# A change to a kernel

A Trainium2 kernel in Tile. Each change is traced through the code before it is run; then its result is given, and at the end why.

## The inputs

From the reference program:

~~~python
D_MODEL = 1024
BATCH = 1
SEQ = 1024
DEPTH = 1
CHUNK = 64
Q_BLOCK = 128
POOL_WIDTH = D_MODEL // 2
POOL_WINDOWS = (2, 4, 8, 16)
N_POOL_GROUPS = len(POOL_WINDOWS)
POOL_GROUP = POOL_WIDTH // N_POOL_GROUPS
SB_HEAD_DIM = 64
SB_HEADS = (D_MODEL // 2) // SB_HEAD_DIM
SB_WIDTH = SB_HEADS * SB_HEAD_DIM
IN_WIDTH = POOL_WIDTH + 3 * SB_WIDTH
N_BRANCHES = 2
D_FF = 4 * D_MODEL
RMS_EPS = 1e-6
kernel_name = "hybrid_pool_stickbreak_block"
_drawn_inputs = setup_inputs
def setup_inputs(seed: int = 0) -> dict:
    key = jax.random.key(seed)
    ks = jax.random.split(key, 20)
    f32 = jnp.float32
    nrm = lambda k, shape, fan_in: jax.random.normal(k, shape, f32) * (fan_in ** -0.5)
    gain = lambda k, n: 1.0 + 0.02 * jax.random.normal(k, (n,), f32)
    return {
        "x": jax.random.normal(ks[0], (BATCH, SEQ, D_MODEL), f32),
        "g_pre_mix": gain(ks[1], D_MODEL),
        "w_in": nrm(ks[2], (D_MODEL, IN_WIDTH), D_MODEL),
        "w_pool_mix": nrm(ks[3], (N_POOL_GROUPS, POOL_GROUP, POOL_GROUP), POOL_GROUP),
        "pool_scale": gain(ks[4], POOL_WIDTH),
        "w_br_pool": nrm(ks[5], (POOL_WIDTH, D_MODEL), POOL_WIDTH),
        "w_br_sb": nrm(ks[6], (SB_WIDTH, D_MODEL), SB_WIDTH),
        "w_gate": nrm(ks[7], (D_MODEL, N_BRANCHES * D_MODEL), D_MODEL),
        "b_gate": 0.01 * jax.random.normal(ks[8], (N_BRANCHES * D_MODEL,), f32),
        "w_out": nrm(ks[9], (D_MODEL, D_MODEL), D_MODEL),
        "g_post_mix": gain(ks[10], D_MODEL),
        "g_pre_mlp": gain(ks[11], D_MODEL),
        "w_up": nrm(ks[12], (D_MODEL, D_FF), D_MODEL),
        "w_down": nrm(ks[13], (D_FF, D_MODEL), D_FF),
        "g_post_mlp": gain(ks[14], D_MODEL),
    }
def setup_inputs(seed=0):
    import zlib
    import numpy as np
    out = dict(_drawn_inputs(seed))
    spreads = {}
    factors = {'g_pre_mix': 3.071,
     'pool_scale': 13.29,
     'b_gate': 23.428,
     'g_post_mix': 10.557,
     'g_pre_mlp': 37.414,
     'g_post_mlp': 60.537}
    for name, (base, spread) in spreads.items():
        noise = np.random.default_rng([zlib.crc32(name.encode()), seed]).standard_normal(out[name].shape)
        drawn = base * np.exp(spread * noise) if base else spread * noise
        out[name] = __import__('jax').numpy.asarray(drawn.astype(out[name].dtype))
    for name, factor in factors.items():
        out[name] = (out[name] * factor).astype(out[name].dtype)
    return out
~~~

## The kernel

This version passes the check below. Lines that stand in the diff are not repeated here, as marked.

~~~python
import concourse.bass as bass
import concourse.tile as tile
from concourse import mybir
F32 = mybir.dt.float32
F32R = mybir.dt.float32r
BF16 = mybir.dt.bfloat16
AF = mybir.ActivationFunctionType
ALU = mybir.AluOpType
PSUM = bass.MemoryType.PSUM
DRAM = bass.MemoryType.DRAM
P = 128
H = 512
NK = 8
EPS = 1e-6
TABLES = "natural_log_exp_and_others"
N_U, N_QK, N_V, N_G, N_BR, N_OUT, N_UP, N_DN = 4, 8, 4, 16, 8, 8, 32, 32
O_U = 0
O_QK = O_U + N_U
O_V = O_QK + N_QK
O_G = O_V + N_V
O_BR = O_G + N_G
O_OUT = O_BR + N_BR
O_UP = O_OUT + N_OUT
O_DN = O_UP + N_UP
N_W = O_DN + N_DN
V_PRE_MIX, V_POST_MIX, V_PRE_MLP, V_POST_MLP, V_PSC, V_BG, N_VEC = 0, 8, 16, 24, 32, 36, 52
class Block:
    def __init__(self, tc, x, w, wmix, vec, eye, eyeb, maskb, rcnt, out):
        self.tc, self.nc = tc, tc.nc
        self.x, self.w, self.wmix, self.vec, self.out = x, w, wmix, vec, out
        self.consts = (eye, eyeb, maskb, rcnt)
# ... lines 32 to 37 stand in the diff
        nc.sync.dma_start(raw, self.w[g])
        hi = self.wp.tile([P, 1024], F32R, name="whi", tag="whi", bufs=3)
        lo = self.wp.tile([P, 1024], F32R, name="wlo", tag="wlo", bufs=3)
        nc.scalar.copy(hi, raw)
        nc.vector.tensor_sub(lo, raw, hi.bitcast(F32))
        self.prepped[key] = (hi, lo)
    def weights(self, key, ahead=1):
        i = self.order_at[key]
        while self.next_prep <= min(i + ahead, len(self.order) - 1):
            k, g = self.order[self.next_prep]
            self.prep(k, g)
            self.next_prep += 1
        return self.prepped[key]
    def set_order(self, order):
        self.order = order
        self.order_at = {k: i for i, (k, _) in enumerate(order)}
        assert len(self.order_at) == len(order)
    def mm3(self, ps, terms, first=True, last=True):
        nc = self.nc
        n = len(terms)
        for i, (wh, wl, rh, rl) in enumerate(terms):
# ... lines 59 to 78 stand in the diff
        else:
            nc.scalar.activation(y, ms, AF.Ln, bias=self.eps)
        nc.scalar.activation(y, y, AF.Exp, scale=-0.5)
        nc.vector.scalar_tensor_tensor(out=b, in0=ms, scalar=EPS, in1=y, op0=ALU.add, op1=ALU.mult)
        nc.vector.tensor_mul(b, b, y)
        nc.vector.scalar_tensor_tensor(out=y, in0=b, scalar=-3.0, in1=y, op0=ALU.add, op1=ALU.mult)
        return y
# ... lines 86 to 92 stand in the diff
    def build(self):
# ... lines 94 to 115 stand in the diff
                    order.append((f, O_QK + 2 * f[1] + (f[0] == "k")))
        order += [(("br", e), O_BR + e) for e in range(8)]
        order += [(("out", hf, e), O_OUT + e) for hf in range(2) for e in range(8)]
        for c in range(4):
            if c == 0:
                order += [(("up", c, f, hf), O_UP + 8 * c + f) for hf in range(2) for f in range(8)]
            else:
                order += [(("up", c, f), O_UP + 8 * c + f) for f in range(8)]
            if c == 3:
                order += [(("dn", c, e, hf), O_DN + 8 * c + e) for hf in range(2) for e in range(8)]
            else:
                order += [(("dn", c, e), O_DN + 8 * c + e) for e in range(8)]
        self.set_order(order)
        cp = tc.alloc_tile_pool(name="const", bufs=1, side="left")
        self.wp = tc.alloc_tile_pool(name="weights", bufs=1, side="left")
        self.big = tc.alloc_tile_pool(name="big", bufs=1, side="left")
        dp = tc.alloc_tile_pool(name="scratch", bufs=1, space=DRAM)
        self.gscr = [dp.tile([P, 1024], F32, name=f"gscr{i}") for i in range(16)]
        self.yscr = [dp.tile([P, 1024], F32, name=f"yscr{i}") for i in range(4)]
        self.xscr = [[dp.tile([P, H], F32, name=f"xscr{h}_{e}") for e in range(8)] for h in range(2)]
        nc.scalar.preload_act_table_set(TABLES)
        self.ones = cp.tile([P, P], F32, name="ones")
        nc.vector.memset(self.ones, 1.0 / 1024.0)
        self.one1 = cp.tile([P, 1], F32, name="one1")
        nc.vector.memset(self.one1, 1.0)
        self.eps = cp.tile([P, 1], F32, name="eps")
        nc.vector.memset(self.eps, EPS)
        self.vt = cp.tile([P, N_VEC], F32, name="vt")
        nc.gpsimd.dma_start(self.vt, self.vec)
        self.gn = cp.tile([P, 32], F32, name="gn")
        nc.vector.tensor_scalar(out=self.gn, in0=self.vt[:, 0:32], scalar1=-0.5, scalar2=None, op0=ALU.mult)
        self.eye = cp.tile([P, P], F32, name="eye")
# ... lines 148 to 154 stand in the diff
        self.phase_mlp()
        for p in (self.big, self.wp, cp, dp):
# ... lines 157 to 247 stand in the diff
                s = self.qp.tile([P, 1024], F32R, name=f"qs{2 * p + i}", tag="qs", bufs=3)
                for a in (0, 64):
# ... lines 250 to 295 stand in the diff
        p, j = h // 2, h % 2
        q, qs, k = self.qk[("q", p)][j], self.qk[("qs", p)][j], self.qk[("k", p)][j]
        w = (i + 1) * P
        z = self.zps.tile([P, 1024], F32, name="z", tag="z", bufs=2)
        pieces = [(0, max(256, min(H, w)))]
        if w > H:
            pieces.append((H, max(256, w - H)))
        tt = slice(i * P, i * P + P)
        for c, n in pieces:
            last = c + n >= w
            nc.tensor.matmul(z[:, c : c + n], q[:, tt], k[:, c : c + n], start=True, stop=False)
            nc.tensor.matmul(z[:, c : c + n], qs[:, tt], k[:, c : c + n], start=False, stop=not last)
            if last:
                nc.tensor.matmul(z[:, w - P : w], self.eyeb, self.maskb, start=False, stop=True)
        tl = self.tp.tile([P, 1024], F32, name="T", tag="T", bufs=4)
        t, zz = tl[:, :w], z[:, :w]
        nc.scalar.activation(t, zz, AF.Abs)
        nc.scalar.activation(t, t, AF.Exp, scale=-1.0)
        nc.scalar.activation(t, t, AF.Ln, bias=1.0)
        nc.vector.scalar_tensor_tensor(out=t, in0=zz, scalar=0.0, in1=t, op0=ALU.max, op1=ALU.add)
        tr = tl[:, w - 1 :: -1]
        nc.vector.tensor_tensor_scan(tr, self.one1.to_broadcast([P, w]), tr, 0.0, ALU.mult, ALU.add)
        nc.vector.tensor_sub(t, zz, t)
        self.last_exp = nc.scalar.activation(t, t, AF.Exp)
        return tl
    def att_out(self, h, g, a):
        nc = self.nc
        o = self.zps.tile([P, 256], F32, name="o", tag="o", bufs=1)
        hd = (h % 4) * P
        for m in range(g + 1):
            diag = m == g
            at = self.zps.tile([P, H], F32, name="at", tag="at", bufs=1)
            hi = self.tp.tile([P, H], F32R, name="ahi", tag="ahi", bufs=2)
            lo = self.tp.tile([P, H], F32R, name="alo", tag="alo", bufs=2)
            for b, (s, tt) in enumerate(((2 * m + 1, 0), (2 * m + 1, 1), (2 * m, 0), (2 * m, 1))):
# ... lines 331 to 336 stand in the diff
                nc.gpsimd.memset(lo[:, 0:P].bitcast(F32), 0.0)
            nc.scalar.copy(hi[:, c0:], at[:, c0:])
            nc.vector.tensor_sub(lo[:, c0:], at[:, c0:], hi[:, c0:].bitcast(F32))
            for s, c in ((2 * m + 1, 0), (2 * m, 256)):
                v = self.v[(h // 4, s)].rearrange("p h x -> p (h x)")[:, hd : hd + P]
                nc.tensor.matmul(o, v, hi[:, c : c + 256], start=m == 0 and c == 0, stop=False)
                nc.tensor.matmul(o, v, lo[:, c : c + 256], start=False, stop=diag and c == 256)
        b = 64 * (h % 2)
# ... lines 345 to 389 stand in the diff
            nc.sync.dma_start(r, self.yscr[g])
            yh.append(pp.tile([P, 1024], F32R, name=f"yh{g}"))
            yl.append(pp.tile([P, 1024], F32R, name=f"yl{g}"))
            nc.scalar.copy(yh[g], r)
            nc.vector.tensor_sub(yl[g], r, yh[g].bitcast(F32))
        for p in range(4):
            oh.append(pp.tile([P, 1024], F32R, name=f"oh{p}"))
            ol.append(pp.tile([P, 1024], F32R, name=f"ol{p}"))
            nc.scalar.copy(oh[p], self.oT[p])
            nc.vector.tensor_sub(ol[p], self.oT[p], oh[p].bitcast(F32))
        mg = []
        for h in range(2):
            hi = self.big.tile([P, NK, H], F32R, name=f"mg_hi{h}", tag=f"big_hi{h}")
            lo = self.big.tile([P, NK, H], F32R, name=f"mg_lo{h}", tag=f"big_lo{h}")
            mg.append((hi, lo))
        after = self.last_exp
        for e in range(8):
            gates = []
            for i in (e, 8 + e):
                gt = pp.tile([P, 1024], F32, name="gate", tag="gate", bufs=4)
                nc.sync.dma_start(gt, self.gscr[i])
                with tc.issue_after(after.ins):
                    after = nc.scalar.activation(gt, gt, AF.Sigmoid, bias=self.vt[:, V_BG + i : V_BG + i + 1])
                gates.append(gt)
            wh, wl = self.weights(("br", e))
            for h in range(2):
                c = slice(h * H, h * H + H)
                ts = []
                for b, (xh, xl) in enumerate(((yh, yl), (oh, ol))):
                    d = self.ps.tile([P, H], F32, name="dbr", tag="d")
                    k0 = 4 * b
                    self.mm3(
                        d,
                        [
                            (wh[:, (k0 + k) * P : (k0 + k + 1) * P], wl[:, (k0 + k) * P : (k0 + k + 1) * P],
                             xh[k][:, c], xl[k][:, c])
                            for k in range(4)
                        ],
                    )
                    t = pp.tile([P, H], F32, name=f"t{b}", bufs=2)
                    nc.vector.tensor_mul(t, gates[b][:, c], d)
                    ts.append(t)
                nc.vector.tensor_add(ts[0], ts[0], ts[1])
                hi, lo = mg[h]
                nc.scalar.copy(hi[:, e, :], ts[0])
                nc.vector.tensor_sub(lo[:, e, :], ts[0], hi[:, e, :].bitcast(F32))
        with tc.issue_after(after.ins):
            self.table_inst = nc.scalar.preload_act_table_set(TABLES).ins
        pp.release()
        self.op.release()
        self.hp = tc.alloc_tile_pool(name="h2", bufs=1, side="right", reuse_waits="tile")
        ch = tc.alloc_tile_pool(name="chain", bufs=1, side="right", reuse_waits="tile")
        self.h2 = []
# ... lines 443 to 495 stand in the diff
            nc.vector.tensor_mul(r, r, r)
            nc.vector.tensor_sub(lo[:, f, :], r, hi[:, f, :].bitcast(F32))
        def down(c, e, h, wt, aT):
            d = self.ps.tile([P, H], F32, name="dd", tag="d")
            self.dense(d, wt, aT[h])
            if c == 0:
                nc.scalar.copy(ff[h][e], d)
            else:
                nc.vector.tensor_add(ff[h][e], ff[h][e], d)
        for c in range(4):
            aT = []
            for h in range(2):
                aT.append((
                    self.big.tile([P, NK, H], F32R, name=f"a_hi{h}", tag=f"big_hi{h}"),
                    self.big.tile([P, NK, H], F32R, name=f"a_lo{h}", tag=f"big_lo{h}"),
                ))
            if c == 0:
# ... lines 513 to 518 stand in the diff
                    for h in range(2):
                        up(c, f, h, wt, aT)
            if c < 3:
                for e in range(8):
                    wt = self.weights(("dn", c, e))
                    for h in range(2):
                        down(c, e, h, wt, aT)
                continue
            x1 = []
            for h in range(2):
                t = self.hp.tile([P, NK, H], F32, name=f"x1_{h}", tag=f"h2_hi{h}")
                for e in range(8):
                    nc.gpsimd.dma_start(t[:, e, :], self.xscr[h][e])
                x1.append(t)
            for h in range(2):
                acc = mp.tile([P, H], F32, name="acc", bufs=1)
                for e in range(8):
                    down(c, e, h, self.weights(("dn", c, e, h)), aT)
                    sq = mp.tile([P, H], F32, name="sq", tag="r", bufs=3) if e else acc
# ... lines 538 to 546 stand in the diff
                        out=t, in0=t, scalar=self.gn[:, V_POST_MLP + e : V_POST_MLP + e + 1], in1=r,
                        op0=ALU.mult, op1=ALU.mult,
                    )
                    nc.vector.tensor_add(t, t, x1[h][:, e, :])
                    (nc.sync, nc.gpsimd)[e % 2].dma_start(self.out[h, e], t)
        mp.release()
        self.hp.release()
        self.ps.release()
def _layout(inputs):
    import numpy as np
    import ml_dtypes
    a = {k: np.asarray(v) for k, v in inputs.items()}
    def tiles(w, n):
        k, e = w.shape
        return w.reshape(k // P, P, e // n, n).transpose(2, 1, 0, 3).reshape(e // n, P, -1)
    w_in = a["w_in"]
    q, k = tiles(w_in[:, 512:1024], P), tiles(w_in[:, 1024:1536], P)
    qk = np.stack([q, k], 1).reshape(8, P, 1024)
    v = tiles(w_in[:, 1536:2048], 256).reshape(2, P, 2, 1024).transpose(0, 2, 1, 3).reshape(4, P, 1024)
    br = np.concatenate([tiles(a["w_br_pool"], P), tiles(a["w_br_sb"], P)], 2)
    dn = np.concatenate([tiles(a["w_down"][c * 1024 : (c + 1) * 1024], P) for c in range(4)], 0)
    w = np.concatenate(
        [tiles(w_in[:, :512], P), qk, v, tiles(a["w_gate"], P), br, tiles(a["w_out"], P), tiles(a["w_up"], P), dn], 0
    )
    names = ("g_pre_mix", "g_post_mix", "g_pre_mlp", "g_post_mlp", "pool_scale", "b_gate")
    vec = np.concatenate([a[n].reshape(-1, P).T for n in names], 1)
    x = a["x"].reshape(2, H, NK, P).transpose(0, 3, 2, 1)
    eye = np.eye(P, dtype=np.float32)
    mask = np.triu(np.full((P, P), -1e30, np.float32))
    rcnt = np.broadcast_to((1.0 / np.arange(1, 17)).astype(np.float32), (P, 16))
    d = {
        "x": x, "w": w, "wmix": a["w_pool_mix"].transpose(1, 0, 2), "vec": vec, "eye": eye,
        "eyeb": eye.astype(ml_dtypes.bfloat16), "maskb": mask.astype(ml_dtypes.bfloat16), "rcnt": rcnt,
    }
    return {n: np.ascontiguousarray(t) for n, t in d.items()}
def kernel(**inputs):
    import concourse.bacc as bacc
    from concourse.bass_utils import run_bass_kernel_spmd
    arrays = _layout(inputs)
    nc = bacc.Bacc("TRN2", target_bir_lowering=False, num_devices=1)
    args = {
        n: nc.dram_tensor(n, t.shape, mybir.dt.from_np(t.dtype), kind="ExternalInput").ap() for n, t in arrays.items()
    }
    args["out"] = nc.dram_tensor("out", (2, 8, P, H), F32, kind="ExternalOutput").ap()
    with tile.TileContext(nc) as tc:
        Block(tc, **args).build()
    r = run_bass_kernel_spmd(nc, [arrays], core_ids=[0])
    return r.results[0]["out"].transpose(0, 3, 1, 2).reshape(1, 1024, 1024)
~~~

## The check

Each version is built for the chip and then run in the instruction-level simulator with its race detector on. The run must end, and the outputs must be finite and agree with the reference within bounds. A version can fail by a data race, a semaphore race, a deadlock, NaN or inf, wrong values, a read of memory that it has not written, or a refusal by the build. The simulator fills memory that was never written with NaN and refuses most reads of bytes that still belong to an earlier tile. Tile gives a tile its slot at its first write; tiles of one tag take their slots in the order in which the code first writes them, while other ready work may be reordered; a deadlock over slots is found when the kernel is built.

## Change 1, to the kernel above

~~~diff
--- before.py
+++ after.py
@@ -32,6 +32,7 @@
         self.sched = []
         self.next_prep = 0
         self.prepped = {}
+        self.side, self.side_at, self.steps = None, None, 0
     def prep(self, key, g):
         nc = self.nc
         raw = self.wp.tile([P, 1024], F32, name="wraw", tag="wraw", bufs=2)
@@ -59,20 +60,31 @@
             nc.tensor.matmul(ps, wh, rh, start=first and i == 0, stop=False)
             nc.tensor.matmul(ps, wh, rl, start=False, stop=False)
             nc.tensor.matmul(ps, wl, rh, start=False, stop=last and i == n - 1)
-    def dense(self, ps, wt, rhs, c0=0, cn=H):
+    def dense_steps(self, ps, wt, rhs, c0=0, cn=H):
         wh, wl = wt
         rh, rl = rhs
-        self.mm3(
-            ps,
-            [
-                (wh[:, k * P : k * P + P], wl[:, k * P : k * P + P], rh[:, k, c0 : c0 + cn], rl[:, k, c0 : c0 + cn])
-                for k in range(NK)
-            ],
-        )
-    def rstd(self, ms, pool, n=H, bufs=2):
-        nc = self.nc
-        y = pool.tile([P, H], F32, name="ny", tag="ny", bufs=bufs)[:, :n]
-        b = pool.tile([P, H], F32, name="nb", tag="nb", bufs=1)[:, :n]
+        for k in range(NK):
+            a, b, c = slice(k * P, k * P + P), slice(c0, c0 + cn), (k == 0, k == NK - 1)
+            self.mm3(ps, [(wh[:, a], wl[:, a], rh[:, k, b], rl[:, k, b])], *c)
+            self.tick()
+            yield
+    def dense(self, ps, wt, rhs, c0=0, cn=H):
+        for _ in self.dense_steps(ps, wt, rhs, c0, cn):
+            pass
+    def beside(self, gen):
+        self.side, self.steps = gen, 0
+        self.side_at = next(gen, None)
+    def tick(self):
+        self.steps += 1
+        while self.side_at is not None and self.steps >= self.side_at:
+            self.side_at = next(self.side, None)
+    def finish_side(self):
+        while self.side_at is not None:
+            self.side_at = next(self.side, None)
+    def rstd(self, ms, pool, tmp, n=H, bufs=2, out=None):
+        nc = self.nc
+        y = out if out is not None else pool.tile([P, H], F32, name="ny", tag="ny", bufs=bufs)[:, :n]
+        b = pool.tile([P, H], F32, name="nb", tag=tmp[0], bufs=tmp[1])[:, :n]
         if self.table_inst is not None:
             with self.tc.issue_after(self.table_inst):
                 nc.scalar.activation(y, ms, AF.Ln, bias=self.eps)
@@ -86,7 +98,7 @@
     def split_gain(self, src, gain, r, hi, lo, pool):
         nc = self.nc
         n = src.shape[-1]
-        f = pool.tile([P, H], F32, name="nf", tag="nf", bufs=2)[:, :n]
+        f = pool.tile([P, H], F32, name="nf", tag="nf", bufs=4)[:, :n]
         nc.vector.scalar_tensor_tensor(out=f, in0=src, scalar=gain, in1=r, op0=ALU.mult, op1=ALU.mult)
         nc.scalar.copy(hi, f)
         nc.vector.tensor_sub(lo, f, hi.bitcast(F32))
@@ -94,22 +106,22 @@
         tc, nc = self.tc, self.nc
         self.table_inst = None
         order = [(("u", g), O_U + g) for g in (0, 1, 2, 3)]
-        order += [(("q", 0), O_QK), (("k", 0), O_QK + 1), (("v", 0, 0), O_V), (("v", 0, 1), O_V + 1)]
+        order += [(("q", 0), O_QK), (("k", 0), O_QK + 1)]
         self.fill = {
-            0: [("g", 0), ("g", 8), ("g", 1)],
-            1: [("q", 1), ("k", 1), ("g", 9)],
-            2: [("g", 2), ("g", 10), ("g", 3)],
+            0: [("v", 0), ("g", 0), ("g", 8)],
+            1: [("q", 1), ("k", 1), ("g", 1)],
+            2: [("g", 9), ("g", 2), ("g", 10)],
             3: [("q", 2), ("k", 2), ("v", 1)],
-            4: [("g", 11), ("g", 4), ("g", 12)],
-            5: [("q", 3), ("k", 3), ("g", 5)],
-            6: [("g", 13), ("g", 6), ("g", 14)],
-            7: [("g", 7)],
+            4: [("g", 3), ("g", 11), ("g", 4)],
+            5: [("q", 3), ("k", 3), ("g", 12)],
+            6: [("g", 5), ("g", 13), ("g", 6)],
+            7: [("g", 14), ("g", 7)],
             8: [("g", 15)],
         }
         for h in range(9):
             for f in self.fill[h]:
                 if f[0] == "v":
-                    order += [(("v", 1, 0), O_V + 2), (("v", 1, 1), O_V + 3)]
+                    order += [(("v", f[1], j), O_V + 2 * f[1] + j) for j in range(2)]
                 elif f[0] == "g":
                     order.append((f, O_G + f[1]))
                 else:
@@ -148,7 +160,11 @@
         self.eyeb = cp.tile([P, P], BF16, name="eyeb")
         self.maskb = cp.tile([P, P], BF16, name="maskb")
         self.rcnt = cp.tile([P, 16], F32, name="rcnt")
-        self.op = tc.alloc_tile_pool(name="oT", bufs=1, side="right")
+        self.rp = tc.alloc_tile_pool(name="row", bufs=1, side="left")
+        self.rb = [self.rp.tile([P, H], F32, name=f"rb{h}") for h in range(2)]
+        self.rcol = cp.tile([P, NK], F32, name="rcol")
+        self.dps = tc.alloc_tile_pool(name="att_d", bufs=2, space=PSUM)
+        self.zps = tc.alloc_tile_pool(name="att_z", bufs=1, space=PSUM)
         self.phase_in()
         self.phase_attention()
         self.phase_post()
@@ -157,91 +173,166 @@
             p.release()
     def phase_in(self):
         tc, nc = self.tc, self.nc
-        pp = tc.alloc_tile_pool(name="in", bufs=1, side="right")
-        ps = tc.alloc_tile_pool(name="in_ps", bufs=8, space=PSUM)
-        self.hT = []
-        xs = [pp.tile([P, NK, H], F32, name=f"x{h}") for h in range(2)]
-        for h in range(2):
-            for k in range(0, NK, 2):
-                eng = (nc.sync, nc.scalar, nc.gpsimd, nc.sync)[k // 2] if h == 0 else (nc.gpsimd, nc.scalar)[(k // 2) % 2]
-                eng.dma_start(xs[h][:, k : k + 2, :], self.x[h][:, k : k + 2, :])
+        pa = tc.alloc_tile_pool(name="in_a", bufs=1, side="right")
+        xs = [pa.tile([P, NK, H], F32, name=f"x{h}") for h in range(2)]
+        def load(h, k):
+            nc.sync.dma_start(xs[h][:, k : k + 2, :], self.x[h][:, k : k + 2, :])
+        load(0, 0)
+        self.weights(("u", 0), 0)
+        load(0, 2)
+        self.weights(("u", 1), 0)
+        load(0, 4)
+        load(0, 6)
+        self.weights(("u", 2), 0)
+        for k in range(0, NK, 2):
+            load(1, k)
         for t, src in zip((self.eye, self.eyeb, self.maskb, self.rcnt), self.consts):
             nc.gpsimd.dma_start(t, src)
-        wm = pp.tile([P, 4, P], F32, name="wm")
-        nc.gpsimd.dma_start(wm, self.wmix)
-        self.weights(("u", 1), 0)
+        self.hT = []
+        accs = []
         for h in range(2):
-            ms = ps.tile([P, H], F32, name="ms", tag="d")
-            for k in range(NK):
-                sq = pp.tile([P, H], F32, name="sq", bufs=3)
-                nc.scalar.activation(sq, xs[h][:, k, :], AF.Square)
-                nc.tensor.matmul(ms, self.ones, sq, start=k == 0, stop=k == NK - 1)
-            r = self.rstd(ms, pp)
             hi = self.big.tile([P, NK, H], F32R, name=f"hT_hi{h}", tag=f"big_hi{h}")
             lo = self.big.tile([P, NK, H], F32R, name=f"hT_lo{h}", tag=f"big_lo{h}")
+            self.hT.append((hi, lo))
+            acc = pa.tile([P, H], F32, name="acc", bufs=2)
+            accs.append(acc)
             for k in range(NK):
-                self.split_gain(xs[h][:, k, :], self.gn[:, k : k + 1], r, hi[:, k, :], lo[:, k, :], pp)
-            self.hT.append((hi, lo))
-        us = [pp.tile([P, 1024], F32, name=f"u{g}") for g in range(4)]
-        for pair in ((0, 1), (2, 3)):
-            for h in range(2):
-                for g in pair:
-                    d = ps.tile([P, H], F32, name="du", tag="d")
-                    self.dense(d, self.weights(("u", g), 1 if g == pair[-1] and h else 0), self.hT[h])
-                    nc.scalar.copy(us[g][:, h * H : h * H + H], d)
-        wmh = pp.tile([P, 4, P], F32R, name="wmh")
-        wml = pp.tile([P, 4, P], F32R, name="wml")
+                g = self.gn[:, k : k + 1]
+                nc.scalar.activation(hi[:, k, :], xs[h][:, k, :], AF.Copy, scale=g)
+                nc.vector.scalar_tensor_tensor(
+                    out=lo[:, k, :], in0=xs[h][:, k, :], scalar=g, in1=hi[:, k, :].bitcast(F32),
+                    op0=ALU.mult, op1=ALU.subtract,
+                )
+            for k in range(NK):
+                sq = pa.tile([P, H], F32, name="sq", bufs=3) if k else acc
+                nc.scalar.activation(sq, xs[h][:, k, :], AF.Square)
+                if k:
+                    nc.gpsimd.tensor_add(acc, acc, sq)
+        def stats(h):
+            ms = self.zps.tile([P, H], F32, name="ms", tag="at", bufs=1)
+            nc.tensor.matmul(ms, self.ones, accs[h], start=True, stop=True)
+            self.rstd(ms, pa, ("sq", 3), out=self.rb[h])
+            rt = self.zps.tile([P, H], F32, name="rt", tag="at", bufs=1)
+            for j in range(4):
+                nc.tensor.transpose(rt[:, j * P : j * P + P], self.rb[h][:, j * P : j * P + P], self.eye)
+            nc.vector.tensor_copy(
+                self.rcol[:, 4 * h : 4 * h + 4].rearrange("p (j o) -> p j o", o=1),
+                rt.rearrange("p (j o) -> p j o", o=P)[:, :, 0:1],
+            )
+        z0 = self.zps.tile([P, 1024], F32, name="zu0", tag="z", bufs=2)
+        z1 = self.zps.tile([P, 1024], F32, name="zu1", tag="z", bufs=2)
+        d2 = [self.dps.tile([P, H], F32, name="du", tag="d") for _ in range(2)]
+        dst = [[z[:, h * H : h * H + H] for h in range(2)] for z in (z0, z1)] + [d2]
+        gens = [self.dense_steps(dst[g][0], self.weights(("u", g), 0), self.hT[0]) for g in range(3)]
+        for k in range(NK):
+            for g in gens:
+                next(g)
+        for g in gens:
+            next(g, None)
+        def stats_side():
+            yield 2
+            stats(0)
+            yield 14
+            stats(1)
+        pb = None
+        us = {}
+        for g in range(3):
+            if g == 0:
+                self.beside(stats_side())
+            self.dense(dst[g][1], self.weights(("u", g), 1), self.hT[1])
+        self.finish_side()
+        pa.release()
+        kw = dict(side="right", reuse_waits="tile")
+        self.op = tc.alloc_tile_pool(name="oT", bufs=1, **kw)
+        self.qp = tc.alloc_tile_pool(name="qk", bufs=1, **kw)
+        self.vp = tc.alloc_tile_pool(name="v", bufs=1, **kw)
+        pb = tc.alloc_tile_pool(name="in_b", bufs=1, **kw)
+        self.sp = pb
+        self.qk, self.v = {}, {}
+        def u_out(g, ps):
+            if g not in us:
+                us[g] = pb.tile([P, 1024], F32, name="u", tag="u", bufs=2)
+            for h, d in ps:
+                nc.vector.tensor_mul(us[g][:, h * H : h * H + H], d, self.rb[h])
+        wm = pb.tile([P, 4, P], F32, name="wm", tag="win", bufs=2)
+        nc.gpsimd.dma_start(wm, self.wmix)
+        wmh = pb.tile([P, 4, P], F32R, name="wmh")
+        wml = pb.tile([P, 4, P], F32R, name="wml")
         nc.scalar.copy(wmh, wm)
         nc.vector.tensor_sub(wml, wm, wmh.bitcast(F32))
-        self.pool_jobs = []
         def pool_group(g):
             u = us[g]
             cur = u
             for i in range(g + 1):
                 sh = 1 << i
-                nxt = pp.tile([P, 1024], F32, name="win", tag="win", bufs=3)
+                nxt = pb.tile([P, 1024], F32, name="win", tag="win", bufs=2)
                 nc.vector.tensor_add(nxt[:, sh:], cur[:, sh:], cur[:, : 1024 - sh])
                 nc.scalar.copy(nxt[:, :sh], cur[:, :sh])
                 cur = nxt
             w = 1 << (g + 1)
-            pl = pp.tile([P, 1024], F32, name="pl", tag="win", bufs=3)
             nc.vector.scalar_tensor_tensor(
-                out=pl[:, w:], in0=cur[:, w:], scalar=1.0 / w, in1=u[:, w:], op0=ALU.mult, op1=ALU.subtract
+                out=cur[:, w:], in0=cur[:, w:], scalar=1.0 / w, in1=u[:, w:], op0=ALU.mult, op1=ALU.subtract
             )
-            nc.vector.tensor_mul(pl[:, :w], cur[:, :w], self.rcnt[:, :w])
-            nc.vector.tensor_sub(pl[:, :w], pl[:, :w], u[:, :w])
-            ph = pp.tile([P, 1024], F32R, name="ph", bufs=1)
-            pq = pp.tile([P, 1024], F32R, name="pq", bufs=1)
-            nc.scalar.copy(ph, pl)
-            nc.vector.tensor_sub(pq, pl, ph.bitcast(F32))
-            y = pp.tile([P, 1024], F32, name="ym", tag="win", bufs=3)
+            nc.vector.tensor_mul(cur[:, :w], cur[:, :w], self.rcnt[:, :w])
+            nc.vector.tensor_sub(cur[:, :w], cur[:, :w], u[:, :w])
+            return cur
+        def pool_mix(g, cur):
             for h in range(2):
                 c = slice(h * H, h * H + H)
-                d = ps.tile([P, H], F32, name="dm", tag="d")
-                self.mm3(d, [(wmh[:, g, :], wml[:, g, :], ph[:, c], pq[:, c])])
-                nc.scalar.activation(y[:, c], d, AF.Copy, scale=self.vt[:, V_PSC + g : V_PSC + g + 1])
-            nc.gpsimd.dma_start(self.yscr[g], y)
-        for g in range(4):
-            pool_group(g)
-        ps.release()
-        pp.release()
+                ph = pb.tile([P, H], F32R, name="ph")
+                pq = pb.tile([P, H], F32R, name="pq")
+                nc.scalar.copy(ph, cur[:, c])
+                nc.vector.tensor_sub(pq, cur[:, c], ph.bitcast(F32))
+                d = self.zps.tile([P, H], F32, name="dm", tag="o", bufs=1)
+                self.mm3(d, [(wmh[:, g, :], wml[:, g, :], ph, pq)])
+                nc.scalar.activation(cur[:, c], d, AF.Copy, scale=self.vt[:, V_PSC + g : V_PSC + g + 1])
+            nc.gpsimd.dma_start(self.yscr[g], cur)
+        u_out(2, list(enumerate(dst[2])))
+        pooled = pool_group(2)
+        for h in range(2):
+            d = self.dps.tile([P, H], F32, name="du", tag="d")
+            self.dense(d, self.weights(("u", 3)), self.hT[h])
+            u_out(3, [(h, d)])
+        self.run(self.job_qk("q", 0, 0))
+        pool_mix(2, pooled)
+        pooled = pool_group(3)
+        u_out(0, list(enumerate(dst[0])))
+        self.run(self.job_qk("q", 0, 1))
+        self.run(self.job_qk("k", 0, 0))
+        pool_mix(3, pooled)
+        pooled = pool_group(0)
+        u_out(1, list(enumerate(dst[1])))
+        self.run(self.job_qk("k", 0, 1))
+        vg = self.job_v(0)
+        for _ in range(6):
+            next(vg)
+        pool_mix(0, pooled)
+        pooled = pool_group(1)
+        for _ in range(10):
+            next(vg)
+        pool_mix(1, pooled)
+        self.vg = vg
+        pb.release()
+    def run(self, gen):
+        for _ in gen:
+            pass
     def job_qk(self, kind, p, h):
         nc = self.nc
         d = self.dps.tile([P, H], F32, name="dqk", tag="d")
         if (kind, p) not in self.qk:
-            ts = [self.qp.tile([P, 1024], F32R, name=f"{kind}{2 * p + i}", tag=kind, bufs=3) for i in range(2)]
-            self.qk[(kind, p)] = ts
+            self.qk[(kind, p)] = [
+                self.qp.tile([P, 1024], F32R, name=f"{kind}{2 * p + i}", tag=kind, bufs=3) for i in range(2)
+            ]
         ts = self.qk[(kind, p)]
-        self.dense(d, self.weights((kind, p)), self.hT[h])
+        yield from self.dense_steps(d, self.weights((kind, p)), self.hT[h])
         sc = 0.125 if kind == "q" else 1.0
         c = slice(h * H, h * H + H)
+        s = self.sp.tile([P, H], F32, name="qs", tag="gs", bufs=2)
+        nc.vector.scalar_tensor_tensor(out=s, in0=d, scalar=sc, in1=self.rb[h], op0=ALU.mult, op1=ALU.mult)
         for i in range(2):
             b, o = 64 * i, 64 - 64 * i
-            nc.scalar.activation(ts[i][b : b + 64, c], d[b : b + 64, :], AF.Copy, scale=sc)
-            nc.vector.scalar_tensor_tensor(
-                out=ts[i][o : o + 64, c], in0=d[b : b + 64, :], scalar=sc,
-                in1=ts[i][b : b + 64, c].bitcast(F32), op0=ALU.mult, op1=ALU.subtract,
-            )
+            nc.scalar.copy(ts[i][b : b + 64, c], s[b : b + 64, :])
+            nc.vector.tensor_sub(ts[i][o : o + 64, c], s[b : b + 64, :], ts[i][b : b + 64, c].bitcast(F32))
         if kind == "q" and h == 1:
             sw = []
             for i in range(2):
@@ -250,46 +341,45 @@
                     nc.sync.dma_start(s[a : a + 64, :].bitcast(F32), ts[i][64 - a : 128 - a, :].bitcast(F32))
                 sw.append(s)
             self.qk[("qs", p)] = sw
-    def job_v(self, grp, ts):
+    def job_v(self, grp):
         nc = self.nc
         w = [self.weights(("v", grp, j), 1 - j) for j in range(2)]
-        for t in ts:
+        for t in (7, 6, 5, 4, 3, 2, 1, 0):
             d = self.dps.tile([P, H], F32, name="dv", tag="d")
             h, c = t // 4, (t % 4) * P
             rh, rl = self.hT[h]
-            for j in range(2):
-                wh, wl = w[j]
-                terms = []
-                for k in range(4):
-                    a = rh[:, 4 * j + k, c : c + P]
-                    b = rl[:, 4 * j + k, c : c + P]
-                    terms.append((a, b, wh[:, k * 256 : k * 256 + 256], wl[:, k * 256 : k * 256 + 256]))
-                self.mm3(d[:, :256], terms, first=j == 0, last=j == 1)
+            for k in range(NK):
+                wh, wl = w[k // 4]
+                b = slice((k % 4) * 256, (k % 4) * 256 + 256)
+                self.mm3(
+                    d[:, :256], [(rh[:, k, c : c + P], rl[:, k, c : c + P], wh[:, b], wl[:, b])], k == 0, k == NK - 1
+                )
+                if k % 2:
+                    yield
             v = self.vp.tile([P, 4, P], F32R, name=f"v{grp}_{t}", tag="v", bufs=12)
             dd = d[:, :256].rearrange("p (h x) -> p h x", h=4)
-            nc.scalar.copy(v[:, :, 0:64], dd)
-            nc.vector.tensor_sub(v[:, :, 64:128], dd, v[:, :, 0:64].bitcast(F32))
+            r = self.rcol[:, t : t + 1]
+            nc.scalar.activation(v[:, :, 0:64], dd, AF.Copy, scale=r)
+            nc.vector.scalar_tensor_tensor(
+                out=v[:, :, 64:128], in0=dd, scalar=r, in1=v[:, :, 0:64].bitcast(F32), op0=ALU.mult, op1=ALU.subtract
+            )
             self.v[(grp, t)] = v
     def job_gate(self, i, h):
         nc = self.nc
         d = self.dps.tile([P, H], F32, name="dg", tag="d")
-        self.dense(d, self.weights(("g", i)), self.hT[h])
-        s = self.sp.tile([P, H], F32, name="gs", tag="gs", bufs=3)
-        (nc.scalar.copy if (i + h) % 2 else nc.vector.tensor_copy)(s, d)
+        yield from self.dense_steps(d, self.weights(("g", i)), self.hT[h])
+        s = self.sp.tile([P, H], F32, name="gs", tag="gs", bufs=2)
+        nc.vector.tensor_mul(s, d, self.rb[h])
         nc.gpsimd.dma_start(self.gscr[i][:, h * H : h * H + H], s)
-    def filler_list(self, h):
+    def fillers(self, h):
         out = []
         for f in self.fill[h]:
             if f[0] == "v":
-                tl = [7, 6, 5, 4, 3, 2, 1, 0]
-                for j in range(4):
-                    out.append(lambda j=j: self.job_v(1, tl[2 * j : 2 * j + 2]))
+                out.append((16, self.vg) if f[1] == 0 else (32, self.job_v(f[1])))
             elif f[0] == "g":
-                for hf in range(2):
-                    out.append(lambda i=f[1], hf=hf: self.job_gate(i, hf))
+                out += [(8, self.job_gate(f[1], hf)) for hf in range(2)]
             else:
-                for hf in range(2):
-                    out.append(lambda f=f, hf=hf: self.job_qk(f[0], f[1], hf))
+                out += [(8, self.job_qk(f[0], f[1], hf)) for hf in range(2)]
         return out
     def att_scores(self, h, i):
         nc = self.nc
@@ -331,6 +421,7 @@
                 if diag and b == 0:
                     continue
                 nc.tensor.transpose(at[:, b * P : b * P + P], a[tt][:, s * P : s * P + P], self.eye)
+            self.pump(self.w_out)
             c0 = P if diag else 0
             if diag:
                 nc.gpsimd.memset(hi[:, 0:P].bitcast(F32), 0.0)
@@ -345,45 +436,59 @@
         u = self.sp.tile([P, 256], F32, name="ou", tag="ou", bufs=1)
         nc.scalar.copy(u[64:128, :], o[64:128, :])
         nc.vector.tensor_add(self.oT[h // 2][b : b + 64, g * 256 : g * 256 + 256], o[0:64, :], u[64:128, :])
+    def pump(self, share):
+        self.credit += share
+        while self.credit >= 1.0 and self.queue:
+            self.credit -= 1.0
+            self.advance()
+        if not self.queue:
+            self.credit = 0.0
+    def advance(self):
+        if next(self.queue[0], self) is self:
+            self.queue.pop(0)
     def phase_attention(self):
         tc = self.tc
         self.oT = [self.op.tile([P, 1024], F32, name=f"oT{p}") for p in range(4)]
         kw = dict(side="right", reuse_waits="tile")
-        self.qp = tc.alloc_tile_pool(name="qk", bufs=1, **kw)
-        self.vp = tc.alloc_tile_pool(name="v", bufs=1, **kw)
         self.tp = tc.alloc_tile_pool(name="att", bufs=1, **kw)
         self.sp = tc.alloc_tile_pool(name="att_s", bufs=1, **kw)
-        self.dps = tc.alloc_tile_pool(name="att_d", bufs=2, space=PSUM, reuse_waits="tile")
-        self.zps = tc.alloc_tile_pool(name="att_z", bufs=1, space=PSUM, reuse_waits="tile")
-        self.qk, self.v = {}, {}
-        for kind in ("q", "k"):
-            for h in range(2):
-                self.job_qk(kind, 0, h)
-        self.job_v(0, (7, 6, 5, 4, 3, 2, 1, 0))
+        self.credit, self.queue = 0.0, []
+        self.w_out = 2.0
         prev = None
         for h in range(8):
-            fl = self.filler_list(h)
-            n, done, emitted = len(fl), 0.0, 0
+            while self.queue:
+                self.advance()
+            fl = self.fillers(h)
+            n = sum(a for a, _ in fl)
+            self.queue = [g for _, g in fl]
+            w_in = max(0.0, (n - 10 * self.w_out) / 36.0)
             for g in (3, 2, 1, 0):
                 a = []
                 for i in (2 * g, 2 * g + 1):
                     a.append(self.att_scores(h, i))
-                    done += (i + 1) / 36.0
-                    while emitted < min(n, int(done * n + 1e-6)):
-                        fl[emitted]()
-                        emitted += 1
+                    self.pump(w_in * (i + 1))
                 if prev is not None:
+                    while prev[0] == 0 and self.queue and (0, 0) not in self.v:
+                        self.advance()
+                    while prev[0] == 4 and self.queue and (1, 0) not in self.v:
+                        self.advance()
                     self.att_out(*prev)
                 prev = (h, g, a)
+        while self.queue:
+            self.advance()
+        self.queue = [g for _, g in self.fillers(8)]
+        for _ in range(8):
+            self.advance()
+        self.w_out = 8.0
         self.att_out(*prev)
-        for f in self.filler_list(8):
-            f()
-        for p in (self.zps, self.dps, self.sp, self.tp, self.vp, self.qp):
+        while self.queue:
+            self.advance()
+        for p in (self.sp, self.tp, self.vp, self.qp, self.zps, self.dps, self.rp):
             p.release()
     def phase_post(self):
         tc, nc = self.tc, self.nc
         pp = tc.alloc_tile_pool(name="post", bufs=1, side="right", reuse_waits="tile")
-        self.ps = tc.alloc_tile_pool(name="ps", bufs=8, space=PSUM, reuse_waits="tile")
+        self.ps = tc.alloc_tile_pool(name="ps", bufs=7, space=PSUM, reuse_waits="tile")
         oh, ol, yh, yl = [], [], [], []
         for g in range(4):
             r = pp.tile([P, 1024], F32, name="yr", tag="gate", bufs=4)
@@ -443,53 +548,67 @@
         for h in range(2):
             mix = []
             acc = ch.tile([P, H], F32, name="acc", bufs=1)
-            for e in range(8):
-                d = self.ps.tile([P, H], F32, name="do", tag="d")
-                self.dense(d, self.weights(("out", h, e)), mg[h])
-                m = ch.tile([P, H], F32, name="mix", tag="mix", bufs=11)
+            def mix_out(e, d):
+                m = ch.tile([P, H], F32, name="mix", tag="mix", bufs=12)
                 nc.scalar.copy(m, d)
-                sq = ch.tile([P, H], F32, name="sq", bufs=2) if e else acc
+                sq = ch.tile([P, H], F32, name="sq", tag="nf", bufs=4) if e else acc
                 nc.scalar.activation(sq, d, AF.Square)
                 if e:
                     nc.vector.tensor_add(acc, acc, sq)
                 mix.append(m)
-            ms = self.ps.tile([P, H], F32, name="ms", tag="d")
-            nc.tensor.matmul(ms, self.ones, acc, start=True, stop=True)
-            r = self.rstd(ms, ch)
-            acc2 = ch.tile([P, H], F32, name="acc", bufs=1)
             for e in range(8):
-                xr = ch.tile([P, H], F32, name="xr", bufs=2)
-                nc.sync.dma_start(xr, self.x[h][:, e, :])
-                m = mix[e]
-                nc.vector.scalar_tensor_tensor(
-                    out=m, in0=m, scalar=self.gn[:, V_POST_MIX + e : V_POST_MIX + e + 1], in1=r,
-                    op0=ALU.mult, op1=ALU.mult,
-                )
-                nc.vector.tensor_add(m, m, xr)
-                nc.gpsimd.dma_start(self.xscr[h][e], m)
-                sq = ch.tile([P, H], F32, name="sq", bufs=2) if e else acc2
-                nc.scalar.activation(sq, m, AF.Square)
-                if e:
-                    nc.vector.tensor_add(acc2, acc2, sq)
-            ms = self.ps.tile([P, H], F32, name="ms", tag="d")
-            nc.tensor.matmul(ms, self.ones, acc2, start=True, stop=True)
-            r = self.rstd(ms, ch)
+                d = self.ps.tile([P, H], F32, name="do", tag="d")
+                for k, _ in enumerate(self.dense_steps(d, self.weights(("out", h, e)), mg[h])):
+                    if k == 3 and e:
+                        mix_out(e - 1, prev)
+                prev = d
+            mix_out(7, prev)
+            self.finish_side()
             hi = self.hp.tile([P, NK, H], F32R, name=f"h2_hi{h}", tag=f"h2_hi{h}")
             lo = self.hp.tile([P, NK, H], F32R, name=f"h2_lo{h}", tag=f"h2_lo{h}")
-            for e in range(8):
-                self.split_gain(
-                    mix[e], self.gn[:, V_PRE_MLP + e : V_PRE_MLP + e + 1], r, hi[:, e, :], lo[:, e, :], ch
-                )
             self.h2.append((hi, lo))
-        ch.release()
+            self.beside(self.chain(ch, h, mix, acc, hi, lo))
+        self.ch = ch
+    def chain(self, ch, h, mix, acc, hi, lo):
+        nc = self.nc
+        yield 4
+        ms = self.ps.tile([P, H], F32, name="ms", tag="ms", bufs=1)
+        nc.tensor.matmul(ms, self.ones, acc, start=True, stop=True)
+        r = self.rstd(ms, ch, ("nf", 4))
+        acc2 = ch.tile([P, H], F32, name="acc2", bufs=1)
+        for e in range(8):
+            yield 8 + 3 * e
+            xr = ch.tile([P, H], F32, name="xr", bufs=2)
+            nc.sync.dma_start(xr, self.x[h][:, e, :])
+            m = mix[e]
+            nc.vector.scalar_tensor_tensor(
+                out=m, in0=m, scalar=self.gn[:, V_POST_MIX + e : V_POST_MIX + e + 1], in1=r,
+                op0=ALU.mult, op1=ALU.mult,
+            )
+            nc.vector.tensor_add(m, m, xr)
+            nc.gpsimd.dma_start(self.xscr[h][e], m)
+            sq = ch.tile([P, H], F32, name="sq", tag="nf", bufs=4) if e else acc2
+            nc.scalar.activation(sq, m, AF.Square)
+            if e:
+                nc.vector.tensor_add(acc2, acc2, sq)
+        yield 38
+        ms = self.ps.tile([P, H], F32, name="ms", tag="ms", bufs=1)
+        nc.tensor.matmul(ms, self.ones, acc2, start=True, stop=True)
+        r = self.rstd(ms, ch, ("nf", 4))
+        for e in range(8):
+            yield 42 + 2 * e
+            self.split_gain(mix[e], self.gn[:, V_PRE_MLP + e : V_PRE_MLP + e + 1], r, hi[:, e, :], lo[:, e, :], ch)
     def phase_mlp(self):
         tc, nc = self.tc, self.nc
-        mp = tc.alloc_tile_pool(name="mlp", bufs=1, side="right", reuse_waits="tile")
-        ff = [[mp.tile([P, H], F32, name=f"ff{h}_{e}") for e in range(8)] for h in range(2)]
+        mp = None
         def up(c, f, h, wt, aT):
             d = self.ps.tile([P, H], F32, name="du", tag="d")
             self.dense(d, wt, self.h2[h])
-            r = mp.tile([P, H], F32, name="r", tag="r", bufs=3)
+            r = (
+                mp.tile([P, H], F32, name="r", tag="r", bufs=3)
+                if mp is not None
+                else self.ch.tile([P, H], F32, name="r", tag="nf", bufs=4)
+            )
             hi, lo = aT[h]
             nc.scalar.activation(r, d, AF.Relu)
             nc.scalar.activation(hi[:, f, :], r, AF.Square)
@@ -513,6 +632,11 @@
                 for h in range(2):
                     for f in range(8):
                         up(c, f, h, self.weights(("up", c, f, h)), aT)
+                    if h == 0:
+                        self.finish_side()
+                        self.ch.release()
+                        mp = tc.alloc_tile_pool(name="mlp", bufs=1, side="right", reuse_waits="tile")
+                        ff = [[mp.tile([P, H], F32, name=f"ff{i}_{e}") for e in range(8)] for i in range(2)]
             else:
                 for f in range(8):
                     wt = self.weights(("up", c, f))
@@ -538,9 +662,9 @@
                     nc.scalar.activation(sq, ff[h][e], AF.Square)
                     if e:
                         nc.vector.tensor_add(acc, acc, sq)
-                ms = self.ps.tile([P, H], F32, name="ms", tag="d")
+                ms = self.ps.tile([P, H], F32, name="ms", tag="ms", bufs=1)
                 nc.tensor.matmul(ms, self.ones, acc, start=True, stop=True)
-                r = self.rstd(ms, mp, bufs=1)
+                r = self.rstd(ms, mp, ("r", 3), bufs=1)
                 for e in range(8):
                     t = ff[h][e]
                     nc.vector.scalar_tensor_tensor(
~~~

### Trace

1. Hunks in order.
- `__init__`: side-generator state.
- `dense_steps`, `beside`, `tick`; `rstd` takes a temporary tag and `out`.
- `split_gain`: `nf` 4 bufs.
- Weight order: `("v",0,*)` moves into `fill[0]`; gates reshuffled.
- `build`: left pool `row` (`rb`), `rcol`; PSUM pools `dps`, `zps` allocated early.
- `phase_in`: `hT` holds gain·x without rstd; `stats`; `u` in `z`/`d` tiles; pools `in_a`, `in_b`; tags `u`, `win`, `gs`.
- `job_qk`, `job_v`, `job_gate`: generators scaling by `rb`, `rcol`; staging tile `s`.
- `att_out`: `pump`; `phase_attention`: queue, release order.
- `phase_post`: `ps` 7 bufs, tag `ms`, `mix` 12, `chain`.
- `phase_mlp`: late `mp`, tags `nf`, `ms`, `r`.

2. Is the scaling right? With y ≈ rstd and b = (ms+eps)·y² ≈ 1, `rstd` returns (b−3)·y ≈ −2·rstd. `gn` is −0.5·g, so `hT`·`rb` gives g·x·rstd. `rb[h]` is equal on all partitions because `ones` is the stationary operand. Transposing block j puts token 128j+p on partition p, so `rcol[:, 4h+j]` matches t = 4h+j in `job_v`. The signs and indices agree.

3. PSUM banks. `dps`: `d` 2 banks. `zps`: `z` 2×2, `at` 1, `o` 1 (`dm` is 2 KiB). Total 8. After release, `ps`: `d` 7 plus `ms` 1 = 8. The first halves of `z0` and `z1` and the `d` tile are separate banks, so the three interleaved groups do not clear each other's bits. `ms` and `rt` share the one `at` slot: `ms` is last read inside `rstd`, before `rb` is finished and transposed, so no cycle forms.

4. Weight slots, `whi`/`wlo` 3 bufs. u0, u1, u2 take all three. The call `weights(("u",2),1)` prepares u3; its slot is u0's, whose last readers, `dense(dst[0][1])`, are already traced. q0 reuses u1's slot, k0 u2's. In `job_v(0)`, v00 and v01 stay live across the generator. `weights(("g",0))` would also prepare g8, a fourth tile, but `advance` runs only `queue[0]`, so `vg` is exhausted first. The slots suffice.

5. `vg` by hand. Each t yields 4 times, the last after k=7 and before `v` is written. Sixteen `next` calls in `phase_in` cover t=7,6,5,4, but `v` for t=4 is written on the next advance. That `d` tile holds one `d` slot, and the next allocation of the tag is t=3, after it. At h=0, n=32 and w_in=12/36. The loop `while prev[0] == 0 ... (0, 0) not in self.v` makes sure that `vg` is finished before the first `att_out`. For v1, head 3's queue is drained at the start of h=4. `v` has 12 bufs: v1 t=7..4 are fresh, t=3..0 reuse v0 t=7..4. Those are last read by `att_out(3,3)` (s=0..7) and `att_out(3,2)` (s≤5). At h=3, n=64−16=48, w_in=28/36. Credit: g=3 gives 11.7, plus 2 from `att_out(2,0)`; g=2 gives 8.6 (22.2), `att_out(3,3)` adds 8 (30.2); g=1 gives 5.4 (35.7), `att_out(3,2)` adds 6 (41.7); g=0 gives 2.3 (44), then +4 (48). q and k cost 9 advances each, 36 in all. v1 t=3 is written at advance 36+21=57, in the drain, after all those readers are traced. No cycle.

6. Tags `u` and `win`, 2 bufs each. u2, u3, then u0 after `pool_group(2)` read u2, then u1 after `pool_group(3)`. `win`: wm(A), group 2 steps B, A, B. Group 3's first step takes A; its second needs B, released after `pool_mix(2)`, traced earlier. It ends in B; group 0 takes A; group 1 takes B, then A after `pool_mix(0)`. Every reader precedes the reuse. The in-place updates have equal input and output ranges.

7. `d` slots in `phase_in`: both `d2` tiles are read by `u_out(2, ...)` before the u3 tiles are made. `rb` is written by `stats` at ticks 2 and 14 of 24, before its first read.

8. SBUF space in KiB per partition. Left: weights 8+12+12=32, big 4×16=64, row 4, const about 2: 102. `in_a`: 32+4+6=42. Then oT 16, qk 3 tags×12=36, v 12×2=24, `in_b` 8+8+4+4+4=28: total 206. This is near the limit, so in bytes: const ones 512, eye 512, eyeb 256, maskb 256, vt 208, gn 128, rcnt 64, rcol 32, one1 and eps 32 each padded, about 2,050. Sum 104,450+106,496=210,946, below about 208 KiB. Attention: T 16, ahi/alo 8, gs 4, ou 1 = 29, total 211,970, still below. It equals the earlier total, since `gs` lost 2... corrected: `gs` lost 2 KiB and `row` added 4, net +2 KiB, leaving about 1 KiB. Chain: left 98, h2 64, acc 2, acc2 2, mix 24, nf 8, ny 4, xr 4 = 206 plus small constants counted in the 98 as 2; `oT` is released. About 210,950. It fits against the approximate 208 KiB.

9. Post-phase slots. `mix` 12 bufs: h=1's e=0..3 are fresh; e=4 is written at k=3 of e=5, tick 44, and needs mix0[0], split at tick 42. `tick` runs before the `yield`, so e=5 (tick 52) needs mix0[1] (44), e=6 (60) mix0[2] (46), e=7 mix0[3] (48). All are earlier. `acc` has one buf: h=1's first write is at tick 12, after chain(0)'s matmul at tick 4. `h2[1]` is completed by `tick`, with `finish_side` as a guard, before `up` with h=1. `a_hi0` follows `mg[0]`'s readers. This is sound.

10. Operand legality in `job_qk`. The new line is `nc.vector.tensor_sub(ts[i][o : o + 64, c], s[b : b + 64, :], ts[i][b : b + 64, c]...)`. Both SBUF inputs start at partition b. The Trainium skill, "VectorE: DVE Perf Modes", says the back end refuses differing start partitions among SBUF inputs; these are equal. `nc.gpsimd.tensor_add(acc, acc, sq)` is SBUF only. The `job_v` instruction has one PSUM input, and `r` and `in1` start at partition 0.

11. Precision of the hi/lo split. `hi` is the rounded g·x, and `lo` recomputes g·x minus `hi` in fp32, so the sum holds.

12. Pool release order. Right side: `pa` is freed first; the stack is op, qp, vp, pb, then tp, sp; it unwinds sp, tp, vp, qp. PSUM unwinds zps, dps. `rp` is the top of the left side. `ch` is released before `mp` is allocated above `hp`. `ps` reuses banks with `reuse_waits="tile"`. `self.sp` is looked up when a generator runs, so later jobs use `att_s`, and `vg` uses no tile of `pb`.

13. Table set: `phase_in` uses Ln, Exp, Square and Copy under the preloaded set. The `q`/`k`/`qs` tags (3 bufs) were already filled at odd heads; the fourth tile needs head h−1's scores, traced earlier.

14. No certain fault was found. The main risks are the SBUF margin of about 1 KiB during attention and pool reuse across `pa`. The riskiest new access is the reuse of `mix` slots, closed by `yield 42 + 2 * e` coming before tick 44. The version is expected to pass.

Verdict before the run: it passes the check (chance of passing: 66 in 100).

### Result

The version passed the check.

## Why change 1 passed

A near version deadlocked:

~~~text
DeadlockException: Deadlock detected!
Tile xr_6194 (needed by I-6195, InstDMACopy from kernel.py::577) is waiting for a slot of tag 'xr' (without tag= or offset=, a tile's tag is its name) of pool 'chain' (bufs=2); all of that tag's slots are held by xr_6150, xr_6177.
Tile mix_5958 (needed by I-5959, InstTensorCopy from kernel.py::555) is waiting for a slot of tag 'mix' (without tag= or offset=, a tile's tag is its name) of pool 'chain' (bufs=12); all of that tag's slots are held by mix_5446, mix_5480, mix_5516, mix_5552, mix_5588, mix_5624, mix_5660, mix_5696, mix_5751, mix_5801, mix_5861, mix_5913.
[cut]
~~~

From that version to this one:

~~~diff
--- before.py
+++ after.py
@@ -549,7 +549,5 @@
             mix = []
             acc = ch.tile([P, H], F32, name="acc", bufs=1)
-            for e in range(8):
-                d = self.ps.tile([P, H], F32, name="do", tag="d")
-                self.dense(d, self.weights(("out", h, e)), mg[h])
+            def mix_out(e, d):
                 m = ch.tile([P, H], F32, name="mix", tag="mix", bufs=12)
                 nc.scalar.copy(m, d)
@@ -559,4 +557,11 @@
                     nc.vector.tensor_add(acc, acc, sq)
                 mix.append(m)
+            for e in range(8):
+                d = self.ps.tile([P, H], F32, name="do", tag="d")
+                for k, _ in enumerate(self.dense_steps(d, self.weights(("out", h, e)), mg[h])):
+                    if k == 3 and e:
+                        mix_out(e - 1, prev)
+                prev = d
+            mix_out(7, prev)
             self.finish_side()
             hi = self.hp.tile([P, NK, H], F32R, name=f"h2_hi{h}", tag=f"h2_hi{h}")
~~~

The tightest place is tag `mix`, `bufs=12`. Half 0 holds 8 tiles until `chain` splits them, so half 1 finds only 4 free slots, and its e=4 needs the slot of half 0's `mix[0]`. That tile's last reader, `split_gain`, is traced at tick 42 (`yield 42 + 2 * e`).

The rule comes from the check and the message: a tile gets its slot at its first write, tiles of one tag are first written in code order, and a cycle over slots is found at build.

The near version wrote `m` straight after `self.dense`, so e=4 came at tick 40, before 42. Its message shows `mix_5958` waiting while twelve tiles hold the tag: 8 plus 4. The message is cut and does not name the closing edge. Likely the `sq` traced behind that copy is stuck with it, and being of tag `nf` it precedes `split_gain`'s `f`. The `xr_6194` wait is likely downstream, in half 1's `chain`.

Here `if k == 3 and e: mix_out(e - 1, prev)` moves e=4, 5, 6 to ticks 44, 52, 60, and e=7 follows tick 64. The slots they need are last read at ticks 42, 44, 46, 48. Each reader is traced first. The chip was not run.

The trace in hindsight. Step 9 decided it; ticks 44 against 42 recount correctly.

Step 5 has false numbers. "At h=0, n=32 and w_in=12/36": n is 16+16+16=48, w_in 28/36. "n=64−16=48, w_in=28/36" at h=3: n is 64, w_in 44/36, and credit runs 20.3, 41.8, 56.3, 64. "In the drain" is false: advance 57 falls in g=0 of head 3. Its slot's last reader, `att_out(3,3)`, is still traced earlier, so the conclusion stands.

The pass settles step 8's margin of about 1 KiB against an approximate limit, and the pool reuse after `pa`. Step 12 rested on unprinted builder behaviour for release order.

To carry over. When a generator interleaves one phase's last reads with the next phase's writes into the same pool tag, count ticks and check that each tile beyond `bufs` is first written after the last reader of the slot it needs has been traced. Recount the pacing sums from the list that defines them.
